# A change to a kernel

A Trainium2 kernel in raw Bass. Each change is traced through the code before it is run; then its result is given, and at the end why.

## The inputs

From the reference program:

~~~python
D_MODEL = 1024
BATCH = 1
SEQ = 256
DEPTH = 1
ROPE_THETA = 500000.0
NORM_EPS = 1e-6
BLOCK_Q = 128
MLA_HEADS = 8
MLA_NOPE_DIM = 64
MLA_ROPE_DIM = 32
MLA_QK_DIM = MLA_NOPE_DIM + MLA_ROPE_DIM
MLA_V_DIM = 64
MLA_Q_RANK = 384
MLA_KV_RANK = 256
MLA_WIDTH = MLA_HEADS * MLA_V_DIM
DIFF_HEADS = 4
DIFF_HEAD_DIM = 64
DIFF_V_DIM = 2 * DIFF_HEAD_DIM
DIFF_ROT_DIM = DIFF_HEAD_DIM // 4
DIFF_QK_WIDTH = DIFF_HEADS * 2 * DIFF_HEAD_DIM
DIFF_WIDTH = DIFF_HEADS * DIFF_V_DIM
N_BRANCHES = 2
IN_SIZES = (MLA_Q_RANK, MLA_KV_RANK, MLA_ROPE_DIM, DIFF_QK_WIDTH, DIFF_QK_WIDTH, DIFF_WIDTH, N_BRANCHES * D_MODEL)
IN_WIDTH = MLA_Q_RANK + MLA_KV_RANK + MLA_ROPE_DIM + 2 * DIFF_QK_WIDTH + DIFF_WIDTH + N_BRANCHES * D_MODEL
FFN_HIDDEN = ((-(-8 * D_MODEL // 3) + 255) // 256) * 256
GRID_W = 64
CTX_LEN = 256
D_MIX = D_MODEL
D_POOL = D_MIX // 2
POOL_WINDOWS = (2, 4, 8, 16)
POOL_GW = D_POOL // len(POOL_WINDOWS)
D_ATTN = D_MIX - D_POOL
NA_HEADS = 8
NA_KH_MAX = 8
def setup_inputs(seed=0):
    out = dict(first_inputs(seed))
    for name, value in second_inputs(seed + 1).items():
        if name != "x":
            out[name + "_2"] = value
    return out
def setup_inputs(seed=0):
    import zlib
    import numpy as np
    out = dict(_drawn_inputs(seed))
    spreads = {}
    factors = {'norm_mix_g': 2.706,
     'b_gate': 2.768,
     'mla_q_norm_g': 8.0,
     'mla_kv_norm_g': 8.0,
     'diff_lambda_k1': 8.0,
     'diff_lambda_q2': 8.0,
     'diff_subln_g': 5.108,
     'norm_ffn_g': 3.403,
     'ada_b_2': 4.395,
     'norm1_g_2': 4.705,
     'pool_scale_2': 2.796,
     'na_rpb_2': 8.0,
     'norm2_g_2': 8.6}
    for name, (base, spread) in spreads.items():
        noise = np.random.default_rng([zlib.crc32(name.encode()), seed]).standard_normal(out[name].shape)
        drawn = base * np.exp(spread * noise) if base else spread * noise
        out[name] = jnp.asarray(drawn.astype(out[name].dtype))
    for name, factor in factors.items():
        out[name] = (out[name] * factor).astype(out[name].dtype)
    return out
~~~

## The kernel

This version passes the check below. Parts that the changes do not touch are left out, as marked.

~~~python
import math
import numpy as np
import concourse.bass as bass
from concourse import mybir
from concourse.alu_op_type import AluOpType as ALU
F32 = mybir.dt.float32
F32R = mybir.dt.float32r
U32 = mybir.dt.uint32
I32 = mybir.dt.int32
BF16 = mybir.dt.bfloat16
ACT = mybir.ActivationFunctionType
AXX = mybir.AxisListType.X
P = 128
D = 1024
T = 256
NT = T // P
DC = D // P
# ... lines 18 to 46 left out
SLOT = 2 * BLOCK
POOL_SHARE = dict(lat=0, d=0, uq=0, ukv=0, gate=0, b_mla=0, b_diff=0, w_out=0, early=-4, early_G=1, ctx_in2=1, w_gate=0, w_up=0, down=0, wq=1)
AHEAD = 3
UNIT = 256
# ... lines 51 to 57 stand in the diff
OFF = dict(
    gates_T=0, dq=4096, dk=5120, dv=6144, lat=7168, qm=8512, kv=10048, km=12096, lat_hi=13632, lat_lo=14912,
    qm_T=16192, km_T=18240, dq_T=20288, dk_T=21312, o_mla=22336, o_diff=23360,
    xres=24384, xs=26432, score_bufs=26432, prob_T=28480, rope_tmp=29504, rope=30016, small=30304, posi=52288, turns=52296,
    oa_hi=7168, oa_lo=8192, ob_hi=9216, ob_lo=10240, merged=16192, merged_hi=12096, merged_lo=14144,
    c_rows=30688, ada_junk=(51520, 52344), ada_bufs=(0, 1024, 2048, 3072, 47104, 48128, 49152, 12288, 18432, 19456, 20480), ctx_junk=14336,
    ctx_hi=8192, ctx_lo=10240, zx=12288, zc=16384, q_T=18432, k_T=19456, kc_T=20480, attn=21504, pooled_T=22528,
    mix_hi=0, mix_lo=2048, g1row=5120, g2row=30720, band=6144, pool_w=23552, shifted=28480,
# ... lines 66 to 72 stand in the diff
    def __init__(self, sem, order=None):
        self.sem, self.count, self.fixed = sem, 0, order is not None
        self.number = {key: n + 1 for n, key in enumerate(order or ())}
    def at(self, *key):
        return self.sem, self.number[key]
    def inc(self, *key):
        self.count += 1
        if self.fixed:
            assert self.number[key] == self.count, (key, self.count)
        else:
            self.number[key] = self.count
        return self.sem, 1
# ... lines 85 to 87 left out
    def wait_ge(self, sem, value):
        if value > self.passed.get(id(sem), 0):
            self.eng.wait_ge(sem, value)
            self.passed[id(sem)] = value
# ... lines 92 to 98 left out
        self.key, self.src, self.kc, self.n, self.split = key, src, kc, n, split
N_UNITS = NKEYS * NKEYS // UNIT
N_FFN = FFN // UNIT
EARLY_BESIDE_SELECT = SELECT_ORDER.count("E")
EARLY = EARLY_BESIDE_SELECT + EARLY_BESIDE_G
HOT_BUFS = 2
N_WARM, LO_FIRST = 22, 2
N_FILL = 14
WIDE_ROWS, NARROW = 4, 4
# ... lines 108 to 114 stand in the diff
V_LAG = HID_BUFS - 1
N_LATE = N_UNITS - EARLY
UNIT_ORDER = [0] + [v for k in range(N_LATE) for v in (EARLY + k, *range(1 + k * (EARLY - 1) // N_LATE, 1 + (k + 1) * (EARLY - 1) // N_LATE))]
def ring_plan(a, parked_x, parked_g2):
# ... lines 119 to 128 left out
    def plain(key, src, kc, n, before=0):
# ... lines 130 to 165 left out
    for u in range(EARLY):
        panel(("uT", u), a["peer_uT"], D, UNIT * u, UNIT)
    for at in range(N_UNITS + V_LAG):
        if at < N_UNITS and UNIT_ORDER[at] >= EARLY:
            panel(("uT", UNIT_ORDER[at]), a["peer_uT"], D, UNIT * UNIT_ORDER[at], UNIT)
# ... lines 171 to 173 left out
    plain(("end_g2",), parked_g2, 1, D)
    plain(("end_g",), a["final_g"].partition_broadcast(P), 1, D)
    return plan
# ... lines 177 to 183 stand in the diff
        yield "u", EARLY_BESIDE_SELECT + b // 2, b % 2
        if b == PICKS_FROM - 1:
            yield "picks", 0, 0
        while q * (n_blocks - G_FROM) < (b + 1 - G_FROM) * N_G:
            yield "G", q, 0
            q += 1
# ... lines 190 to 192 left out
        for what, n in (("scores", i), ("exp", i - 1), ("turn", i - 2), ("values", i - 3)):
# ... lines 194 to 207 left out
def build(nc, a, out, parked_x, parked_g2, parked_units):
    from contextlib import ExitStack
    ctx = ExitStack()
    with ctx:
        sem = lambda name: ctx.enter_context(nc.semaphore(name))
# ... lines 213 to 264 left out
        use_of, n_used, idle_banks = {}, [0] * 8, list(range(8))
        def psum(*key):
            return banks[use_of[key][0]]
        def full(*key):
            b, n = use_of[key]
            return bank_full[b], n + 1
        def freed(*key):
            b, n = use_of[key]
            return bank_free[b], n + 1
        def fills(*key):
            return bank_full[use_of[key][0]], 1
        def gives(*key):
            return bank_free[use_of[key][0]], 1
# ... lines 278 to 282 left out
        squared = Events(sem("squared"))
        rms_done = Events(sem("rms_done"), pairs_of(("x",)) + [("lat", 0), ("lat", 1), ("lat", 2), ("lat", 3), ("od", 0)]
                          + pairs_of(("ffn", "ctx", "mid", "mix", "peer", "end")))
        x4 = Events(sem("x4"), [(t, h) for t in range(NT) for h in range(2)])
        mean_done = Events(sem("mean_done"))
        scaled = [Events(sem(f"scaled{t}"), pairs_of(("x", "ffn", "peer"), 2)) for t in range(NT)]
        ctx_scaled, mix_scaled = (Events(sem(n), [(t, h) for t in range(NT) for h in range(2)]) for n in ("ctx_scaled", "mix_scaled"))
        chunk_lo = Events(sem("chunk_lo"), pairs_of(SHIFTED, 4))
        normed = Events(sem("normed"), pairs_of(("end",)))
        hi_out = Events(sem("hi_out"))
        trig = Events(sem("trig"))
        angle = Events(sem("angle"), [("sin",), ("cos",)])
        lam_step = Events(sem("lam_step"), [("dots",), ("minus",)])
        lam_exp, silu_c = Events(sem("lam_exp")), Events(sem("silu_c"))
        lat_scaled = Events(sem("lat_scaled"), [(t, j) for t in range(NT) for j in range(2)])
        rope_done = Events(sem("rope_done"), pairs_of(("kpe", "dq", "dk", "qm")))
        km_nope = Events(sem("km_nope"), [(t,) for t in range(NT)])
        km_pe = Events(sem("km_pe"), [(t,) for t in range(NT)])
        att_max, att_exp, att_inv = (Events(sem(n), att_items) for n in ("att_max", "att_exp", "att_inv"))
        od_mixed = Events(sem("od_mixed"), [(h, qb) for h in range(DIFF_H) for qb in range(NT)])
        od_scaled = Events(sem("od_scaled"), [(t, h) for t in range(NT) for h in range(DIFF_H)])
        gate_open = Events(sem("gate_open"))
        unit_gelu = Events(sem("unit_gelu"), [(u,) for u in UNIT_ORDER if u >= EARLY])
        merged_sum, merged_lo = (Events(sem(n), [(j,) for j in range(4)]) for n in ("merged_sum", "merged_lo"))
        ada_done = Events(sem("ada_done"), ADA_STEPS)
        mod_done = Events(sem("mod_done"), [(n,) for n in ("csh1", "csc1", "sh1", "sc1", "g1", "sh2", "sc2", "g2")])
        hid_gated = Events(sem("hid_gated"), units[N_FFN:])
        hid_hi = Events(sem("hid_hi"))
        hid_lo = Events(sem("hid_lo"), units)
        best_done = Events(sem("best_done"))
        cand_done = Events(sem("cand_done"), [(h,) for h in range(PE_H)])
        places_eq = Events(sem("places_eq"))
        places_done = Events(sem("places_done"), [(h,) for h in range(PE_H - 1)])
        picked = Events(sem("picked"), [(h,) for h in range(PE_H)] + [("weight",)])
        top_exp, top_sub = Events(sem("top_exp")), Events(sem("top_sub"), [()])
        hot_eq, hot_hi, hot_done = (Events(sem(n), [(q,) for q in range(N_G)]) for n in ("hot_eq", "hot_hi", "hot_done"))
        G_hi = Events(sem("G_hi"), [(q, j0) for q in range(N_G) for j0 in range(0, TG, TG_BANK)])
        x_in = [sem(f"x{t}_in") for t in range(NT)]
        const_in, cols_in, pos_in, lam_in, subln_in, keys_in, band_in, pool_w_in, x_parked, g2_parked, out_stored = (
            sem(n) for n in ("const_in", "cols_in", "pos_in", "lam_in", "subln_in", "keys_in", "band_in", "pool_w_in",
                             "x_parked", "g2_parked", "out_stored"))
        c_in = sem("c_in")
# ... lines 325 to 331 stand in the diff
        xres, posi = place("xres", NT * D), place("posi", NT, I32)
        n_stat = [0]
        def stat_col(n=1):
            o = n_stat[0]
# ... lines 336 to 362 left out
        act_T = Pair(by_chunk(act_words[:, 0:DC * T]), by_chunk(act_words[:, DC * T:2 * DC * T]))
# ... lines 364 to 389 left out
        for key, n in ADA_POINTS:
# ... lines 391 to 434 left out
        early_buf = [place(f"early{i}", 512, F32, o) for i, o in enumerate(OFF["early"])]
# ... lines 436 to 466 left out
        def tensor_program(e):
            pe = Waits(e)
            def take(*key, among=range(8)):
                b = next(b for b in idle_banks if b in among)
                idle_banks.remove(b)
                use_of[key] = (b, n_used[b])
                n_used[b] += 1
                if n_used[b] > 1:
                    pe.wait_ge(bank_free[b], n_used[b] - 1)
                return banks[b]
# ... lines 477 to 491 left out
            def token_panel(key, x, ready, by_token=False):
                first_i, last_i = span[key][0], span[key][-1]
                n = plan[first_i].n
                opened = [take(key, t) for t in range(NT)]
                k0 = 0
                for i in span[key]:
                    hi, lo, kb = cut_of(i, "hi"), cut_of(i, "lo"), plan[i].kc
                    for tiles in ((0,), (1,)) if by_token and i == last_i else (range(NT),):
                        pe.wait_ge(*hi_of(i))
                        for t in tiles:
                            for k in range(kb):
                                pe.wait_ge(*ready[k0 + k])
# ... lines 504 to 518 left out
            def feature_panel(key, x, ready, among=range(8)):
                first_i, last_i = span[key][0], span[key][-1]
                bank = take(key, among=among)
                k0 = 0
                for i in span[key]:
                    hi, lo, kb = cut_of(i, "hi"), cut_of(i, "lo"), plan[i].kc
                    pe.wait_ge(*hi_of(i))
                    for j in range(2):
                        for k in range(kb):
                            pe.wait_ge(*ready[k0 + k])
                            for part in (x.hi, x.lo):
                                e.matmul(bank[:, j * T:(j + 1) * T], hi[:, k, j * P:(j + 1) * P], part[:, k0 + k, :],
                                         start=i == first_i and j == 0 and k == 0 and part is x.hi, stop=False, skip_group_check=True)
                    pe.wait_ge(*lo_of(i))
                    for j in range(2):
                        for k in range(kb):
                            ins = e.matmul(bank[:, j * T:(j + 1) * T], lo[:, k, j * P:(j + 1) * P], x.hi[:, k0 + k, :],
                                           start=False, stop=i == last_i and j == 1 and k == kb - 1, skip_group_check=True)
                    k0 += kb
                    if i < last_i:
                        ins.then_inc(*frees(i))
                        yield
# ... lines 541 to 549 stand in the diff
                    first, last = i == span[key][0], i == span[key][-1]
                    pe.wait_ge(*hi_of(i))
                    for j in range(2):
                        for k in range(kb):
                            pe.wait_ge(*ready[k0 + k])
                            e.matmul(bank[j][:, :].rearrange("p (w t) -> p w t", w=2), hi[:, k, j * P:(j + 1) * P], act_both[:, k0 + k],
                                     start=first and k == 0, stop=False, skip_group_check=True)
                    pe.wait_ge(*lo_of(i))
                    for j in range(2):
                        for k in range(kb):
                            ins = e.matmul(bank[j][:, 0:T], lo[:, k, j * P:(j + 1) * P], act_T.hi[:, k0 + k, :],
                                           start=False, stop=last and k == kb - 1, skip_group_check=True)
                        if last:
                            ins.then_inc(*fills(key, j))
                    k0 += kb
                    if not last:
                        ins.then_inc(*frees(i))
                        yield
                release[span[key][-1]] = [full(key, 1)]
                for j in range(2):
                    give(key, j)
# ... lines 571 to 599 left out
            def head_turns(name, src, dst_blocks, *after):
                for i0 in range(0, len(dst_blocks), 2):
                    bank = take(name, i0)
# ... lines 603 to 692 left out
            for i in range(N_FILL // 2):
                ins = e.matmul(bank[:, :].rearrange("p (c t) -> p c t", c=2), rounded[:, 0, 0:P], rounded[:, 2:4, :], start=True, stop=True)
                if i >= N_FILL // 2 - 2:
                    ins.then_inc(*(fills("fill") if i == N_FILL // 2 - 2 else gives("fill")))
# ... lines 697 to 756 left out
            def beside_na():
                for i, _ in enumerate(token_panel(("in2", 0), act_T, hx)):
                    yield
                    if i == 2:
                        bank = take("fill2")
                        for n in range(4):
                            ins = e.matmul(bank[:, :].rearrange("p (c t) -> p c t", c=2), act_T.hi[:, 0, 0:P], act_T.hi[:, 2:4, :], start=True, stop=True)
                            if n >= 2:
                                ins.then_inc(*(fills("fill2") if n == 2 else gives("fill2")))
# ... lines 766 to 775 left out
            for what, i in NA_ORDER:
# ... lines 777 to 787 left out
                elif what == "turn":
                    bank = take("na", "turn", i)
# ... lines 790 to 794 left out
                elif what == "values":
                    bank = take("na", "values", i)
# ... lines 797 to 806 left out
                elif what == "beside":
# ... lines 808 to 810 left out
            for j in range(2):
                whole(token_panel(("w_out2", j), act_T, mix_in, j == 1))
            gate_row("g2")
            norm_turns("peer")
            h2 = act_chunks("peer")
            take("numbers")
            def key_scores(h):
                bank = take("s", h)
# ... lines 819 to 827 left out
            for what in SELECT_ORDER:
                if what == "H":
                    panel = feature_panel(("wq", n_h), act_T, h2)
# ... lines 831 to 837 left out
                elif what == "E":
                    panel = feature_panel(("uT", n_e), act_T, h2)
                    next(panel)
                    if n_e == 0:
                        key_scores(PE_H - 1)
# ... lines 843 to 853 stand in the diff
                        bank = take("picks", t, among=G_banks)
                        pe.wait_ge(*picked.at(PE_H - 1))
                        pe.wait_ge(*picked.at("weight"))
# ... lines 857 to 860 left out
                else:
                    h = hot[n % HOT_BUFS]
                    for j0 in range(0, TG, TG_BANK):
                        bank = take("G", n, j0, among=G_banks)
# ... lines 865 to 867 left out
                        ins.then_inc(*fills("G", n, j0))
                        give("G", n, j0)
            give("numbers")
            for at in range(N_UNITS + V_LAG):
                if at < N_UNITS and UNIT_ORDER[at] >= EARLY:
                    whole(unit_panel(UNIT_ORDER[at], h2))
                if at >= V_LAG:
                    v = at - V_LAG
                    if v == 0:
                        for b in range(4):
                            take("peer_acc", b)
                    rows_onto("peer_acc", ("v", v), ("peer", v), v == 0, v == N_UNITS - 1)
        hid_used = {}
        def scalar_program(e):
# ... lines 882 to 884 left out
            def hi_until(key, n=None, ahead=AHEAD):
                end = min(span[key][-1 if n is None else n] + ahead, len(plan) - 1)
                while done_hi[0] <= end:
# ... lines 888 to 891 left out
                    if plan[i].split:
                        act.wait_ge(*in_slot(i))
                        e.activation(flat_of(i, "hi"), flat_of(i, "raw"), ACT.Copy).then_inc(hi_done[i % R], 1)
            def norm_scale(stage, src, ready, xs_free):
                total, _, r = rms[stage, 0]
                for w in (*ready, *xs_free):
# ... lines 898 to 901 left out
                for h in range(2):
                    c = slice(h * 512, (h + 1) * 512)
                    e.activation(xs[:, 0, c], src[:, 0, c], ACT.Copy, scale=r).then_inc(*scaled[0].inc(stage, h))
            def half_squares(stage, h, ready, xs_free=()):
                for w in (ready, *xs_free):
# ... lines 907 to 909 left out
            def scale_halves(stage):
                act.wait_ge(*rms_done.at(stage, 0))
                act.wait_ge(*squared.at(stage, 1))
                for h in range(2):
                    c = slice(h * 512, (h + 1) * 512)
                    e.activation(xs[:, 0, c], xr[:, 0, c], ACT.Copy, scale=rms[stage, 0][2]).then_inc(*scaled[0].inc(stage, h))
            def norm_out(stage, gain, shift=None, gain_ready=(), chunks=range(DC // 2)):
                for c2 in chunks:
# ... lines 918 to 926 left out
                    else:
# ... lines 928 to 933 left out
                        ins.then_inc(*gives("norm", stage, c2))
            def copy_out(dst, src, *key):
                act.wait_ge(*full(*key))
                e.activation(dst, src, ACT.Copy).then_inc(*gives(*key))
# ... lines 938 to 942 left out
            def pair_out(name, i0, dst):
                act.wait_ge(*full(name, i0))
                e.activation(dst.hi, by_chunk(psum(name, i0)[:, :]), ACT.Copy).then_inc(*hi_out.inc(name, i0))
# ... lines 946 to 964 left out
            for j, dst in enumerate((dq, dk, dv)):
# ... lines 966 to 973 left out
                if j == 1:
                    for c in range(5):
                        act.wait_ge(*full("latT", c))
                        g = cols[:, COLS["q_norm_g"][0] + c:COLS["q_norm_g"][0] + c + 1]
                        e.activation(lat_T.hi[:, c, :], psum("latT", c)[:, 0:T], ACT.Copy, scale=g).then_inc(*hi_out.inc("latT", c))
# ... lines 979 to 1002 left out
            for what, i in CAUSAL_ORDER:
# ... lines 1004 to 1012 left out
                elif what == "values":
# ... lines 1014 to 1023 left out
                    e.activation(dst, psum("causal", "values", i)[:, it["part"]], ACT.Copy, scale=inv_of[i % 4]).then_inc(*gives("causal", "values", i))
# ... lines 1025 to 1036 left out
            for j in range(4):
                hi_until(("b_diff", j))
                act.wait_ge(*merged_sum.at(j))
                e.activation(merged_T.hi[:, 2 * j:2 * j + 2, :], merged[:, 2 * j:2 * j + 2, :], ACT.Copy).then_inc(*hi_out.inc("merged", j))
# ... lines 1041 to 1047 left out
            for u in range(N_FFN + 1):
                if u < N_FFN:
# ... lines 1050 to 1054 left out
                    e.activation(hid_raw[i], by_chunk(psum(("w_gate", u))[:, :]), ACT.Silu).then_inc(*gives(("w_gate", u)))
# ... lines 1056 to 1059 left out
                    e.activation(hid_pair[i].hi, hid_raw[i], ACT.Copy).then_inc(*hid_hi.inc("ffn", u))
# ... lines 1061 to 1068 left out
                if u == CTX_UNIT:
                    for t in range(NT):
                        act.wait_ge(*rms_done.at("ctx", t))
                        act.wait_ge(*squared.at("ctx", t))
                        for h in range(2):
                            c = slice(h * 512, (h + 1) * 512)
                            e.activation(xs[:, t, c], xs[:, t, c], ACT.Copy, scale=rms["ctx", t][2]).then_inc(*ctx_scaled.inc(t, h))
# ... lines 1076 to 1091 left out
            for t in range(NT):
                act.wait_ge(*rms_done.at("mix", t))
                for h in range(2):
                    c = slice(h * 512, (h + 1) * 512)
                    e.activation(xs[:, t, c], xr[:, t, c], ACT.Copy, scale=rms["mix", t][2]).then_inc(*mix_scaled.inc(t, h))
# ... lines 1097 to 1113 left out
            def beside_na():
# ... lines 1115 to 1120 left out
                for g in range(5):
                    if g < 4 and g % 2 == 0:
                        copy_out(pooled_T[:, g, :], psum("pool", g)[:, 0:T], "pool", g)
                    if g >= 1:
                        act.wait_ge(*full("pool_w", g - 1))
                        e.activation(act_T.hi[:, g - 1, :], psum("pool_w", g - 1)[:, 0:T], ACT.Copy, scale=col("pool_scale", g - 1)).then_inc(*hi_out.inc("pool_w", g - 1))
# ... lines 1127 to 1129 left out
            for what, i in NA_ORDER:
                h, qb, lo = i // NT, i % NT, i // NT % 2 * 64
                buf = sb_ring[i % 4]
                if what == "scores":
# ... lines 1134 to 1136 left out
                    e.activation(buf[:, T:2 * T], psum("na", "scores", i, 1)[:, 0:T], ACT.Copy, scale=NA_SCALE).then_inc(*gives("na", "scores", i, 1))
                    if h % 2 and qb == NT - 1:
                        let_go.add(span["bias", h // 2][0])
                elif what == "exp":
                    act.wait_ge(*att_max.at("na", i))
                    e.activation(buf, buf, ACT.Exp, bias=nmax_of[i % 4], accum_out=tot_of[i % 4]).then_inc(*att_exp.inc("na", i))
                elif what == "turn" and i % 2 == 0:
# ... lines 1144 to 1146 left out
                elif what == "values":
                    act.wait_ge(*att_inv.at("na", i))
                    act.wait_ge(*full("na", "values", i))
                    e.activation(attn[:, qb, h * 64:(h + 1) * 64], psum("na", "values", i)[:, lo:lo + 64], ACT.Copy, scale=inv_of[i % 4]).then_inc(*gives("na", "values", i))
                elif what == "beside":
                    next(beside, None)
            for i0 in (0, 2):
                pair_out("mixa", i0, act_T.part(4 + i0, 2))
# ... lines 1155 to 1160 left out
            def early_out(u):
                b, nth = early_slot(u)
                act.wait_ge(early_stored[b], 16 * nth)
                act.wait_ge(*full(("uT", u)))
                e.activation(by_chunk(early_buf[b]), by_chunk(psum(("uT", u))[:, :]), ACT.Gelu).then_inc(*gives(("uT", u)))
                act.wait_ge(*freed(("uT", u)))
                e.dma_start(parked_units[u], early_buf[b]).then_inc(early_stored[b], 16)
            n_h = n_e = 0
            for what in SELECT_ORDER:
# ... lines 1170 to 1174 left out
                elif what == "E":
                    hi_until(("uT", n_e))
                    if n_e == EARLY_BESIDE_SELECT - 1:
                        act.wait_ge(*top_sub.at())
                        e.activation(topv, topv, ACT.Exp).then_inc(*top_exp.inc())
                    early_out(n_e)
                    n_e += 1
            def G_rounded(q):
                if q == 0:
                    for b in range(3):
                        act.wait_ge(early_stored[b], 16 * len(range(b, EARLY_BESIDE_SELECT, 3)))
                    act.wait_ge(x_parked, 16)
                    act.wait_ge(g2_parked, 16)
                    act.wait_ge(*freed("picks", 1))
                for j0 in range(0, TG, TG_BANK):
# ... lines 1190 to 1195 stand in the diff
                    hi_until(("uT", order[at][1]), order[at][2], 1)
                elif at < len(order) and order[at][0] == "G":
                    q = order[at][1]
                    if q >= HOT_BUFS:
                        G_rounded(q - HOT_BUFS)
                    act.wait_ge(*hot_eq.at(q))
                    for j in range(TG_ACT):
# ... lines 1203 to 1213 stand in the diff
                if at < N_UNITS:
                    i, u = at % HID_BUFS, UNIT_ORDER[at]
                    if u >= EARLY:
                        hi_until(("uT", u))
                        for j in range(2):
                            act.wait_ge(*freed(("uT", u), j))
                        e.activation(hid_raw[i], hid_raw[i], ACT.Gelu).then_inc(*unit_gelu.inc(u))
                    act.wait_ge(*hid_gated.at("peer", at))
                    e.activation(hid_pair[i].hi, hid_raw[i], ACT.Copy).then_inc(*hid_hi.inc("peer", at))
# ... lines 1223 to 1234 left out
        def vector_program(e):
# ... lines 1236 to 1251 left out
            def take_ada(*key):
                for m, name, c in ada_at.get(key, ()):
                    b, nth, _ = ada_slot(m)
# ... lines 1255 to 1257 left out
                    dve.wait_ge(ada_in[b], 16 * (nth + 1))
                    dve.wait_ge(ada_done.sem, max(n - 2, 0))
                    e.tensor_tensor_reduce(ada_junk[n % 2], ada_bufs[b], c_rows[:, row], 1.0, 0.0, ALU.mult, ALU.add,
                                           mcol[name][:, c:c + 1]).then_inc(*ada_done.inc(m, name, c))
            def mod_columns(name):
                part = (PARTS_C if name in PARTS_C else PARTS_X).index(name)
                dve.wait_ge(*ada_done.at(*[s for s in ADA_STEPS if s[1] == name][-1]))
                ins = e.tensor_tensor(mcol[name], mcol[name], col("ada_b", part * DC, DC), ALU.add)
                if "sc" in name:
                    own(ins)
                    ins = e.scalar_tensor_tensor(mcol[name], mcol[name], 1.0, col("norm2_g" if name == "sc2" else "norm1_g", 0, DC), ALU.add, ALU.mult)
                ins.then_inc(*mod_done.inc(name))
            def mean_of(stage, t, width):
                total, mean, _ = rms[stage, t]
                e.tensor_scalar(mean, total, 1.0 / width, EPS, ALU.mult, ALU.add).then_inc(*mean_done.inc(stage, t))
# ... lines 1273 to 1295 left out
            def whole_mean(stage, t):
                total, mean, _ = rms[stage, t]
                e.scalar_tensor_tensor(mean, total, 1.0 / D, first_half[stage, t], ALU.mult, ALU.add).then_inc(*mean_done.inc(stage, t))
# ... lines 1299 to 1311 left out
            def norm_lo(stage, gain=None, dst=None, chunks=range(DC // 2)):
                dst = act_T if dst is None else dst
                for c2 in chunks:
                    if gain is not None:
# ... lines 1316 to 1319 left out
                        ins.then_inc(*gives("norm", stage, c2))
# ... lines 1321 to 1326 left out
            def copy_out(dst, src, *key):
                dve.wait_ge(*full(*key))
                e.tensor_copy(dst, src).then_inc(*gives(*key))
# ... lines 1330 to 1333 left out
            def pair_lo(name, i0, dst):
                dve.wait_ge(*hi_out.at(name, i0))
                e.tensor_tensor(dst.lo, by_chunk(psum(name, i0)[:, :]), dst.hi.bitcast(F32), ALU.subtract).then_inc(*gives(name, i0))
# ... lines 1337 to 1346 left out
            e.memset(red, 0).then_inc(*gives("warm"))
# ... lines 1348 to 1389 left out
            for j, dst in enumerate((dq, dk, dv)):
# ... lines 1391 to 1404 left out
                if j == 1:
                    for c in range(5):
                        dve.wait_ge(*hi_out.at("latT", c))
                        g = cols[:, COLS["q_norm_g"][0] + c:COLS["q_norm_g"][0] + c + 1]
                        e.scalar_tensor_tensor(lat_T.lo[:, c, :], psum("latT", c)[:, 0:T], g, lat_T.hi[:, c, :].bitcast(F32), ALU.mult, ALU.subtract).then_inc(*gives("latT", c))
# ... lines 1410 to 1444 left out
            for what, i in CAUSAL_ORDER:
                it = causal[min(i, N_CAUSAL - 1)]
                buf = sb_ring[i % 4][:, 0:it["n"]]
                if what == "scores":
                    dve.wait_ge(*(full("causal", "turn", i - 4) if i >= 4 else full("norm", "x", DC // 2 - 1)))
                    dve.wait_ge(*full("causal", "scores", i))
                    e.scalar_tensor_tensor(buf, psum("causal", "scores", i)[:, 0:it["n"]], it["scale"], mask[:, 2 * P - it["n"]:2 * P], ALU.mult, ALU.add).then_inc(*gives("causal", "scores", i))
# ... lines 1452 to 1460 left out
                elif what == "values" and it["comp"] == 1:
# ... lines 1462 to 1464 left out
                    e.scalar_tensor_tensor(it["dst"], o2_buf[(h * NT + qb) % 2], lam_neg, it["dst"], ALU.mult, ALU.add).then_inc(*od_mixed.inc(h, qb))
# ... lines 1466 to 1481 left out
            for j in range(4):
# ... lines 1483 to 1488 left out
                e.tensor_tensor(merged[:, 2 * j:2 * j + 2, :], by_chunk(psum(("b_mla", j))[:, :]), gates_T[:, 2 * j:2 * j + 2, :], ALU.mult).then_inc(*gives(("b_mla", j)))
            for j in range(4):
# ... lines 1491 to 1494 left out
                e.tensor_tensor(gb, by_chunk(psum(("b_diff", j))[:, :]), gb, ALU.mult).then_inc(*gives(("b_diff", j)))
                dve.wait_ge(*freed(("b_diff", j)))
                dve.wait_ge(*freed(("b_mla", j)))
                e.tensor_tensor(m, m, gb, ALU.add).then_inc(*merged_sum.inc(j))
                dve.wait_ge(*hi_out.at("merged", j))
                e.tensor_tensor(to.lo, m, to.hi.bitcast(F32), ALU.subtract).then_inc(*merged_lo.inc(j))
            for j in range(2):
                lo_until(("w_out", j), None, AHEAD if j == 0 else 1)
                for t in range(NT):
                    v = xr[:, t, 512 * j:512 * (j + 1)]
                    dve.wait_ge(*full(("w_out", j), t))
                    e.tensor_tensor(v, psum(("w_out", j), t)[:, :], v, ALU.add).then_inc(*gives(("w_out", j), t))
# ... lines 1507 to 1517 left out
            for u in range(N_FFN + 1):
                if u < N_FFN:
# ... lines 1520 to 1527 left out
                    e.tensor_tensor(hid_raw[i], by_chunk(psum(("w_up", u))[:, :]), hid_raw[i], ALU.mult).then_inc(*gives(("w_up", u)))
# ... lines 1529 to 1542 left out
            for t in range(NT):
                for h in range(2):
                    bank = psum("ffn_acc", 2 * h + t)[:, :]
                    dve.wait_ge(*full("ffn_acc", 2 * h + t))
                    e.tensor_tensor(bank, bank, xr[:, t, h * 512:(h + 1) * 512], ALU.add).then_inc(*x4.inc(t, h))
# ... lines 1548 to 1555 left out
            for t in range(NT):
                dve.wait_ge(*rms_done.at("mid", t))
                for h in range(2):
                    c = slice(h * 512, (h + 1) * 512)
                    dve.wait_ge(*x4.at(t, h))
                    e.scalar_tensor_tensor(xr[:, t, c], psum("ffn_acc", 2 * h + t)[:, :], rms["mid", t][2], mid_g[:, c], ALU.mult, ALU.mult).then_inc(*gives("ffn_acc", 2 * h + t))
# ... lines 1562 to 1588 left out
            def beside_na():
# ... lines 1590 to 1597 left out
                for g in range(5):
                    if g < 4 and g % 2:
                        copy_out(pooled_T[:, g, :], psum("pool", g)[:, 0:T], "pool", g)
                    if g >= 1:
                        dve.wait_ge(*hi_out.at("pool_w", g - 1))
                        e.scalar_tensor_tensor(act_T.lo[:, g - 1, :], psum("pool_w", g - 1)[:, 0:T], col("pool_scale", g - 1), act_T.hi[:, g - 1, :].bitcast(F32), ALU.mult, ALU.subtract).then_inc(*gives("pool_w", g - 1))
                    yield
            beside = beside_na()
            for what, i in NA_ORDER:
                h, qb = i // NT, i % NT
                buf = sb_ring[i % 4]
                if what == "scores":
# ... lines 1610 to 1615 left out
                    e.scalar_tensor_tensor(buf[:, 0:T], psum("na", "scores", i, 0)[:, 0:T], NA_SCALE, cut_of(blk, "full")[:, 0, o:o + T], ALU.mult, ALU.add).then_inc(*gives("na", "scores", i, 0))
# ... lines 1617 to 1637 left out
            for j in range(2):
                lo_until(("w_out2", j), None, AHEAD if j == 0 else 1)
                c = slice(512 * j, 512 * (j + 1))
                for t in range(NT):
# ... lines 1642 to 1646 left out
                    e.tensor_tensor(xr[:, t, c], bank, xr[:, t, c], ALU.add).then_inc(*gives(("w_out2", j), t))
# ... lines 1648 to 1683 left out
            def best_pairs(h):
# ... lines 1685 to 1694 left out
                own(e.scalar_tensor_tensor(place_in, in_row[:, 1], float(NARROW * WIDE_ROWS - N_WIDE), in_row[:, 0], ALU.add, ALU.max))
# ... lines 1696 to 1702 left out
            def sum_places(h):
                if h < PE_H - 1:
                    dve.wait_ge(*places_done.at(h))
                e.tensor_reduce(pick[:, :, h, :], eq[:, h % 2], AXX, ALU.add).then_inc(*picked.inc(h))
            n_h = n_d = n_e = 0
            for what in SELECT_ORDER:
# ... lines 1709 to 1711 left out
                elif what == "E":
                    lo_until(("uT", n_e))
# ... lines 1714 to 1729 left out
            own(e.tensor_reduce(total16, topv, AXX, ALU.add))
# ... lines 1731 to 1735 left out
            def hot_equal(q):
                h = hot[q % HOT_BUFS]
                if q >= HOT_BUFS:
                    dve.wait_ge(*full("G", q - HOT_BUFS, TG - TG_BANK))
# ... lines 1740 to 1748 left out
                e.tensor_tensor(rows, rows.bitcast(F32), w_lo_row[:, q * TG:(q + 1) * TG].unsqueeze(2).to_broadcast([P, TG, P]), ALU.mult).then_inc(*hot_done.inc(q))
            def G_sum(q):
                for j0 in range(0, TG, TG_BANK):
# ... lines 1752 to 1761 stand in the diff
                        e.tensor_copy(pT[:, 0:2, c], bank[:, 0:2 * P].rearrange("p (w t) -> p w t", w=2))
                        own(e.tensor_copy(w_hi[:, c], bank[:, 2 * P:3 * P]))
                        e.tensor_tensor(w_lo_row[:, c], bank[:, 2 * P:3 * P], w_hi[:, c].bitcast(F32), ALU.subtract).then_inc(*gives("picks", t))
# ... lines 1765 to 1776 stand in the diff
            n_loaded = [0] * HID_BUFS
            for at in range(N_UNITS + V_LAG):
                if at < N_UNITS:
                    i, u = at % HID_BUFS, UNIT_ORDER[at]
                    if u >= EARLY:
                        lo_until(("uT", u))
                        if at >= HID_BUFS:
                            dve.wait_ge(*hid_used["peer", at - HID_BUFS])
                        for j in range(2):
                            bank, h = psum(("uT", u), j), hid_raw[i][:, j, :]
                            dve.wait_ge(*full(("uT", u), j))
                            own(e.tensor_copy(h, bank[:, T:2 * T]))
                            e.tensor_tensor(h, bank[:, 0:T], h, ALU.add).then_inc(*gives(("uT", u), j))
# ... lines 1790 to 1793 left out
                    dve.wait_ge(*freed("G", N_G - 1, TG - TG_BANK))
# ... lines 1795 to 1801 left out
            for t in range(NT):
                for half_ in range(2):
# ... lines 1804 to 1806 left out
                    e.tensor_tensor(end_x[:, t, c], bank, end_x[:, t, c], ALU.add).then_inc(*gives("peer_acc", 2 * half_ + t))
# ... lines 1808 to 1811 left out
            own(e.tensor_tensor_reduce(end_tmp[:, 1, 512:D], end_x[:, 1, 512:D], end_x[:, 1, 512:D], 1.0, 0.0, ALU.mult, ALU.add, total))
# ... lines 1813 to 1819 left out
        def pool_program(e):
# ... lines 1821 to 1838 left out
            def rope(name, v, c0, heads, stride, half_n, f0, *ready):
# ... lines 1840 to 1842 left out
                for t in range(NT):
# ... lines 1844 to 1856 left out
                    e.tensor_tensor(x2, tm[2], tm[3], ALU.add).then_inc(*rope_done.inc(name, t))
# ... lines 1858 to 1979 left out
        def sync_program(e):
            sp = Waits(e)
            n_loaded = [0]
            def load_until(key, n=None):
                end = min(span[key][-1 if n is None else n] + AHEAD, len(plan) - 1)
                while n_loaded[0] <= end:
# ... lines 1986 to 1999 left out
                    for m in ada_loads.get(i, ()):
                        slot, nth, before = ada_slot(m)
# ... lines 2002 to 2035 left out
            def load_hid(at):
                i, u = at % HID_BUFS, UNIT_ORDER[at]
                sp.wait_ge(*(hid_used["peer", at - HID_BUFS] if at >= HID_BUFS else full("G", N_G - (1 if at else 2), TG - TG_BANK)))
                b, nth = early_slot(u)
                sp.wait_ge(early_stored[b], 16 * (nth + 1))
                e.dma_start(hid_raw[i], parked_units[u].rearrange("p (c t) -> p c t", t=T)).then_inc(hid_in[i], 16)
# ... lines 2042 to 2086 left out
def kernel(**inputs):
# ... lines 2088 to 2116 left out
    parked_units = nc.dram_tensor("parked_units", (EARLY, P, 2 * T), F32, kind="Internal").ap()
# ... lines 2118 to 2120 left out
~~~

## The check

Each version is built for the chip and then run in the instruction-level simulator with its race detector on. The run must end, and the outputs must be finite and agree with the reference within bounds. A version can fail by a data race, a semaphore race, a deadlock, NaN or inf, wrong values, a read of memory that it has not written, or a refusal by the build. The simulator fills memory that was never written with NaN and refuses most reads of bytes that still belong to an earlier tile.

## Change 1, to the kernel above

~~~diff
--- before.py
+++ after.py
@@ -51,7 +51,7 @@
 HID_BUFS = 3
 FFN_ADA_BUFS, LATE_ADA_BUFS = (0, 1, 2, 3, 7, 8, 9, 10), (0, 1, 2, 3, 4, 5, 6)
 SELECT_ORDER = "HDHHDHHDHHDHEDEEDEEDEEDEEDEE"
-EARLY_BESIDE_G = 38
+EARLY_BESIDE_G = 46
 CTX_UNIT = 8
 G_WORDS = NKEYS * T
 SBUF_BASE = 16512
@@ -66,7 +66,7 @@
     warm=16192,
     s=0, cand=4096, pq_T=8192, eq=12288, s_work=14336, cand_work=14848, v12=18432, i12=18944, i12f=19456, abf=19968, keys_T=20480,
     topv=15360, topi=15616, ab=15872, pick=16384, weight=16896,
-    early=(22528, 23040, 23552, 52288),
+    early=(22528, 23040, 23552, 52288, 50304),
     G=0, act_hi=32768, act_lo=34816, ring=36864, hid=36864 + 5 * 2048, const=50176, cols=50840, mod=50968, stat=51024, pick_T=51520, in_row=52864,
 )
 class Events:
@@ -108,7 +108,7 @@
 assert (WIDE_ROWS + 1) * (NARROW + 1) > TOPK
 N_WIDE = WIDE_ROWS * TOPK
 N_CAND = N_WIDE + (TOPK - WIDE_ROWS) * NARROW
-GELU_LATER = 4
+COPY_LATER, SUM_LATER, GELU_LATER = 5, 6, 7
 TG, TG_ACT, TG_BANK = 4, 2, 2
 N_G = T // TG
 PICKS_FROM, G_FROM = 5, 8
@@ -177,7 +177,7 @@
 def early_slot(u):
     if u < EARLY_BESIDE_SELECT:
         return u % 3, u // 3
-    return 3, u - EARLY_BESIDE_SELECT
+    return 3 + (u - EARLY_BESIDE_SELECT) % 2, (u - EARLY_BESIDE_SELECT) // 2
 def expert_matrix_order():
     n_blocks, q = 2 * EARLY_BESIDE_G, 0
     for b in range(n_blocks):
@@ -325,7 +325,8 @@
         ada_in = [sem(f"ada{i}_in") for i in range(len(OFF["ada_bufs"]))]
         warm_set = Events(sem("warm_set"), [()])
         ctx_in, mid_g_in = sem("ctx_in"), sem("mid_g_in")
-        early_stored = [sem(f"early{i}_stored") for i in range(4)]
+        early_stored = [sem(f"early{i}_stored") for i in range(5)]
+        early_left = Events(sem("early_left"), [(u, j) for u in range(EARLY_BESIDE_SELECT, EARLY) for j in range(2)])
         hid_in = [sem(f"hid{i}_in") for i in range(HID_BUFS)]
         act_self, dve_self, pool_self = (Events(sem(f"{n}_self")) for n in ("act", "dve", "pool"))
         const, cols, stat, pick_T = place("const", N_CONST), place("cols", N_COLS), place("stat", 490), place("pick_T", 3 * T)
@@ -541,9 +542,9 @@
                 ins.then_inc(*fills(key))
                 release[last_i] = [full(key)]
                 give(key)
-            def unit_panel(u, ready):
+            def unit_panel(u, ready, among=range(8)):
                 key = ("uT", u)
-                bank = [take(key, j) for j in range(2)]
+                bank = [take(key, j, among=among) for j in range(2)]
                 k0 = 0
                 for i in span[key]:
                     hi, lo, kb = cut_of(i, "hi"), cut_of(i, "lo"), plan[i].kc
@@ -843,11 +844,11 @@
                     whole(panel)
                     n_e += 1
             early_panel = None
-            u_banks, G_banks = idle_banks[0:3], idle_banks[3:7]
+            u_banks, G_banks = idle_banks[0:4], idle_banks[4:7]
             for what, n, b in expert_matrix_order():
                 if what == "u":
                     if b == 0:
-                        early_panel = feature_panel(("uT", n), act_T, h2, u_banks)
+                        early_panel = unit_panel(n, h2, u_banks)
                     next(early_panel, None)
                 elif what == "picks":
                     for t in range(NT):
@@ -1190,6 +1191,19 @@
                     t0 = q * TG + j0
                     act.wait_ge(*full("G", q, j0))
                     e.activation(Gv[:, :, t0:t0 + TG_BANK], psum("G", q, j0)[:, :].rearrange("p (t w i) -> p w i t", t=TG_BANK, w=2)[:, 0], ACT.Copy).then_inc(*G_hi.inc(q, j0))
+            def early_halves(u):
+                b, nth = early_slot(u)
+                act.wait_ge(early_stored[b], 16 * nth)
+                for j in range(2):
+                    act.wait_ge(*full(("uT", u), j))
+                    e.activation(early_buf[b][:, j * T:(j + 1) * T], psum(("uT", u), j)[:, T:2 * T], ACT.Copy).then_inc(*early_left.inc(u, j))
+            def early_gelu(u):
+                b, nth = early_slot(u)
+                for j in range(2):
+                    act.wait_ge(*freed(("uT", u), j))
+                e.activation(early_buf[b], early_buf[b], ACT.Gelu).then_inc(*act_self.inc())
+                act.wait_ge(*act_self.at())
+                e.dma_start(parked_units[u], early_buf[b]).then_inc(early_stored[b], 16)
             order = list(expert_matrix_order())
             for at in range(len(order) + GELU_LATER):
                 if at < len(order) and order[at][0] == "u":
@@ -1203,11 +1217,13 @@
                         h = hot[q % HOT_BUFS][:, j]
                         ins = e.activation(h[:, 1, :], h[:, 2, :].bitcast(F32), ACT.Copy, scale=w_hi[:, q * TG + j:q * TG + j + 1].bitcast(F32))
                     ins.then_inc(*hot_hi.inc(q))
-                if at >= GELU_LATER:
-                    what, n, b = order[at - GELU_LATER]
-                    if what == "u" and b == 1:
-                        early_out(n)
-            G_rounded(N_G - 2)
+                if at == len(order):
+                    G_rounded(N_G - 2)
+                for later, do in ((COPY_LATER, early_halves), (GELU_LATER, early_gelu)):
+                    if 0 <= at - later < len(order):
+                        what, n, b = order[at - later]
+                        if what == "u" and b == 1:
+                            do(n)
             hi_until(("uT", UNIT_ORDER[1]), None, 0)
             G_rounded(N_G - 1)
             for at in range(N_UNITS + V_LAG):
@@ -1752,10 +1768,18 @@
                     v = Gv[:, :, q * TG + j0:q * TG + j0 + TG_BANK]
                     dve.wait_ge(*G_hi.at(q, j0))
                     e.tensor_tensor(v, psum("G", q, j0)[:, :].rearrange("p (t w i) -> p w i t", t=TG_BANK, w=2)[:, 1], v, ALU.add).then_inc(*gives("G", q, j0))
-            for what, n, b in expert_matrix_order():
+            def early_sum(u):
+                for j in range(2):
+                    v = early_buf[early_slot(u)[0]][:, j * T:(j + 1) * T]
+                    dve.wait_ge(*early_left.at(u, j))
+                    e.tensor_tensor(v, psum(("uT", u), j)[:, 0:T], v, ALU.add).then_inc(*gives(("uT", u), j))
+            order = list(expert_matrix_order())
+            for at in range(len(order) + SUM_LATER):
+                what, n, b = order[at] if at < len(order) else ("", 0, 0)
                 if what == "u":
                     lo_until(("uT", n), b, 1)
                 elif what == "picks":
+                    early_sum(EARLY_BESIDE_SELECT)
                     for t in range(NT):
                         c, bank = slice(t * P, (t + 1) * P), psum("picks", t)
                         dve.wait_ge(*full("picks", t))
@@ -1765,12 +1789,17 @@
                     for t in range(NT):
                         dve.wait_ge(*freed("picks", t))
                     own(e.tensor_copy(w_hi_row, w_hi.bitcast(F32).rearrange("p (q j) -> p q j", j=TG)[:, :, TG_ACT:TG]))
-                else:
+                elif what == "G":
                     hot_equal(n)
                     if n >= HOT_BUFS:
                         G_sum(n - HOT_BUFS)
                     hot_left(n)
-            G_sum(N_G - 2)
+                if at == len(order):
+                    G_sum(N_G - 2)
+                if at >= SUM_LATER:
+                    what, n, b = order[at - SUM_LATER]
+                    if what == "u" and b == 1 and n > EARLY_BESIDE_SELECT:
+                        early_sum(n)
             lo_until(("uT", UNIT_ORDER[1]), None, 0)
             G_sum(N_G - 1)
             e.tensor_copy(best[:, 0:1], iota_p[:, 0:1]).then_inc(*gives("numbers"))
~~~

### Trace

1. Hunks in order.
- `EARLY_BESIDE_G` goes 38→46. `SELECT_ORDER` holds 11 E, so EARLY goes 49→57, N_LATE 15→7 and the order has 92 blocks.
- `early` gains a fifth buffer at word 50304, 512 words.
- `COPY_LATER, SUM_LATER, GELU_LATER = 5, 6, 7`.
- `early_slot` alternates slots 3 and 4.
- `early_stored` has five semaphores, and `early_left` is new with fixed order (u, j).
- `unit_panel` takes `among`; beside G it replaces `feature_panel`. PSUM splits into 4 unit banks and 3 G banks.
- Scalar: `early_halves`, `early_gelu`, and `G_rounded(N_G - 2)` moved into the loop.
- Vector: `early_sum`, one special call at "picks", and `G_sum(N_G - 2)` moved.

2. Slots and stores. u=11 gives slot 3, nth 0; u=12 slot 4, nth 0; u=13 slot 3, nth 1; u=56 slot 4, nth 22. `act.wait_ge(early_stored[b], 16 * nth)` precedes each rewrite, so each store has fully landed before the next one shares the semaphore. The Trainium skill (DMA) warns against two DMAs in flight on one semaphore; this wait excludes that. `load_hid` waits `16 * (nth + 1)` through the same function. `parked_units` is sized by EARLY. UNIT_ORDER: k=6 gives 63 and 49..56, so every unit appears once.

3. Arithmetic of a unit. `unit_panel` puts W_hi·x_hi in columns 0:T and W_hi·x_lo in T:2T, then adds W_lo·x_hi into 0:T. `start=first and k == 0` covers the full 512 columns. Scalar copies T:2T to SBUF and increments `early_left`. Vector waits it, adds bank 0:T in place and gives the bank. Scalar waits `freed` for both j, applies Gelu, waits `act_self`, then stores. Vector has one PSUM operand, output fp32 in SBUF. All three terms are present. Scalar's read of the bank precedes Vector's through `early_left`, and `full` keeps TensorE's writes ahead of both: no bank collision. The next TensorE use waits for Vector's give.

4. Event order. `early_left` is listed by u then j, and the scalar loop increments j=0,1 for ascending u. Each bank use now has exactly one give, from `early_sum`. Is `early_sum(11)` issued twice? `n > EARLY_BESIDE_SELECT` excludes it in the loop. Units 12..56 have their b=1 position plus 6 inside `len(order) + SUM_LATER`, so each is summed once. Scalar's last Gelu is reached too: the last b=1 position is below len(order) and the loop runs 7 more.

5. Deadlock at the start. Order: indices 0..4 are blocks 0..4, 5 picks, 6..9 blocks 5..8, 10 G0, 11 block 9, 12 G1, 13 block 10, 14 G2. Ring: 5·2048 words between `ring` and `hid`, so five slots.
- u13 (block 4) needs u11's banks. Vector sums u11 at index 5 before it waits for picks. Scalar reaches `early_halves(11)` at index 6, needing block 6 loaded, whose slot is freed by block 1. PE finished that one.
- u14 (block 6, index 7) needs u12: Vector at 9, which needs block 9, whose slot was block 4's, done. Scalar supplies the halves at 8.
- u15 (block 8, index 9) needs u13: Vector at 12, through G0 and G1, neither of which waits for an earlier G. Block 10 uses block 5's slot, done.
- u16 (index 13) needs u14: Vector at 14, where `hot_equal(2)` waits G0, already issued at index 10.
No cycle in these trips.

6. Three G banks. Each G takes two, so the second take of G n waits for G(n-1, 0), released by `G_sum(n-1)` at Vector's G n+1 entry. PE stands in G n; Vector needs at most two blocks between, with lookahead to B+2, whose slot was B-3's, already used. `hot_equal(n+1)` waits G n-1, complete. Scalar rounds n-1 at the same entry before its `hot_eq` wait. So it moves on. For the middle, unit n+2 starts 5 or 6 indices after n's b=1. Vector's sum at +6 stands behind either a block whose slot is free or a G whose n-2 is done. That also moves.

7. The end. PE's second bank in G63 needs G62 summed. Both engines do G62 when `at == len(order)`, before the remaining halves and sums. Had it stayed after the loop, it would still have come; inside, nothing depends on PE past G63. The pending sums need only complete unit panels. After that, the late unit takes find every bank given.

8. Buffer at 50304..50816. `const` starts at 50176 and `cols` at 50840, so this buffer lies over words 128..640 of the constants. Which constants are still read? Causal `mask` is 256 wide and read only in the causal phase. Picks turns need an identity, and the hot comparison a row of numbers. TensorE holds a bank under `take("numbers")` through the whole G phase, and Vector reads `iota_p[:, 0:1]` immediately before `gives("numbers")`. So `iota_p` lives in PSUM, and the hot comparison need not read const. The identity would have to be in the first 128 words, which the chosen offset leaves free; the const layout is left out. If it lay higher, nothing would order picks (PE index 5) before Scalar's write for u12, which waits only u12's `full` (index 3) and a ring block freed by block 3. This stays open.

9. Earlier readers of const during select (Vector, perhaps Pool): Vector's `sum_places` waits `places_done`. Pool's last head, and any other Pool reader, are in lines left out. Slot 3 at 52288 is as before, written one trip later.

10. Bank split. At that point seven banks are idle ("numbers" holds one), so 4 + 3 are disjoint. Picks takes two of three G banks. `act_both` read by `unit_panel` is the hi/lo view already used for the late units with the same `h2`.

11. Weighing. Sums, events, stores and both stall patterns close on printed lines. The riskiest access is Scalar's write into 50304 over const; `take("numbers")` with `iota_p` and the 128-word offset speak for it. The forecast is a pass, with a race on constants, or a hidden late-phase order, as the remaining risk.

Verdict before the run: it passes the check (chance of passing: 77 in 100).

### Result

The version passed the check. It also gave the right result on a Trainium2 chip.

## Why change 1 passed

A near version deadlocked:

~~~text
DeadlockException: Deadlock detected!
simulate(): machine quiescent with 61 timeline(s) still parked — deadlock:
  core 0 I-11702: parked on SemWait { wait: SyncWait { sync_type: semaphore, id: 125, ant_name: Some("bank5_full"), wait_mode: sem_ge_imm, wait_value: Some(64), wait_reg: None }, receive_overhead_ns: 8 }
  core 0 I-14910: parked on SemWait { wait: SyncWait { sync_type: semaphore, id: 214, ant_name: Some("early_left"), wait_mode: sem_ge_imm, wait_value: Some(91), wait_reg: None }, receive_overhead_ns: 7 }
[cut]
~~~

From that version to this one:

~~~diff
--- before.py
+++ after.py
@@ -1218,4 +1218,6 @@
                         ins = e.activation(h[:, 1, :], h[:, 2, :].bitcast(F32), ACT.Copy, scale=w_hi[:, q * TG + j:q * TG + j + 1].bitcast(F32))
                     ins.then_inc(*hot_hi.inc(q))
+                if at == len(order):
+                    G_rounded(N_G - 2)
                 for later, do in ((COPY_LATER, early_halves), (GELU_LATER, early_gelu)):
                     if 0 <= at - later < len(order):
@@ -1223,5 +1225,4 @@
                         if what == "u" and b == 1:
                             do(n)
-            G_rounded(N_G - 2)
             hi_until(("uT", UNIT_ORDER[1]), None, 0)
             G_rounded(N_G - 1)
@@ -1794,9 +1795,10 @@
                         G_sum(n - HOT_BUFS)
                     hot_left(n)
+                if at == len(order):
+                    G_sum(N_G - 2)
                 if at >= SUM_LATER:
                     what, n, b = order[at - SUM_LATER]
                     if what == "u" and b == 1 and n > EARLY_BESIDE_SELECT:
                         early_sum(n)
-            G_sum(N_G - 2)
             lo_until(("uT", UNIT_ORDER[1]), None, 0)
             G_sum(N_G - 1)
~~~

The tightest place is the end of the order. With 92 blocks, `q * (n_blocks - G_FROM) < (b + 1 - G_FROM) * N_G` gives 63·84 = 5292 < 83·64 = 5312 at b = 90, so G 63 is issued before block 91, the second half of unit 56. G 63 needs two of the three `G_banks`; G 62 holds two until `G_sum(N_G - 2)`.

Here `if at == len(order):` runs that rounding and sum at 157. The copy of unit 56 comes at 156 + 5 = 161 and its sum at 162, so G 63 gets its bank, block 91 runs and unit 56 fills.

The near version kept both calls after the loops. Vector parked on `early_left` 91: units 11 to 55 give 90, so 91 is (56, 0). Scalar parked on `bank5_full` 64, likely unit 56's bank. TensorE, likely in the second take of G 63, waits for the G 62 sum behind that Vector wait. The rule comes from the code: each engine's program runs in order, and a bank is taken again only after its give.

The trace in hindsight. Forecast right, but step 7, which held the deciding place, misjudged it. It said of the G 62 work "Had it stayed after the loop, it would still have come"; the near run deadlocked exactly there, because G 63 (index 155) precedes block 91 (index 156) and unit 56's copy needs that block. Its other half, that the calls at `len(order)` come before the remaining halves and sums, is correct. Its clause "inside, nothing depends on PE past G63" is false as well: the copy and the sum of unit 56 run inside the loops and need block 91, which TensorE issues after G 63. Steps 5 and 6 recount correctly. Steps 8 and 9 rested on the const layout and Pool readers left out, and step 8 guessed at where the identity and `iota_p` lie; the pass and the chip run settle the doubt about 50304 for this version only as far as those runs show.

To carry over. When added work is delayed several trips behind a loop and a drain call follows it, write out the last entries of the issue order and check that no delayed wait needs work queued behind a bank which only the drain call frees.
